# Two-layer hybrid trunk: gated mixing, recurrent scan, latent attention and FFN

A Trainium2 kernel in Tile, and a series of changes to it. Each change is traced through the code, then its result is given.

The kernel runs an even mixer, an FFN, an odd mixer with recurrent scans and latent attention, and a second FFN over 640 tokens kept as five 128-row tiles `ys`. Most weights stream through `want`, `load` and `prep`: a DMA on SP fills a raw tile, which is split into a high and a low float32r part so that `mm3` forms each product from three matmuls into PSUM. `act` and `dve` evict PSUM, `pool` takes part of the elementwise work, and generators in `back` are advanced by `tick` so that side chains interleave with the products. Every tile comes from a pool with a fixed number of slots, and the framework derives waits and slot releases from tile accesses, while SP issues its DMAs in the order written. The odd mixer parks `ys` in the DRAM tile `spill`, uses the same five slots for `zs` and `qt`, and reloads `ys` in the later part of attention.

## The inputs

The reference program's inputs, by name, type and shape:

~~~text
x_prompt: float32 [1, 128, 1024]
x_sample: float32 [1, 512, 1024]
cache_mla_ckv: float32 [1, 1, 256, 256]
cache_mla_krope: float32 [1, 1, 256, 32]
state_rglru: float32 [1, 1, 2, 512]
c: float32 [1, 1024]
c_ctx: float32 [1024]
w_mod: float32 [2, 1024, 6144]
b_mod: float32 [2, 6144]
ln1_g: float32 [2, 1024]
ln1_b: float32 [2, 1024]
ln2_g: float32 [2, 1024]
ln2_b: float32 [2, 1024]
even_w_in: float32 [1, 1024, 1536]
even_w_s: float32 [1, 4, 128, 128]
even_b_s: float32 [1, 4, 128]
even_w_pool: float32 [1, 4, 128, 128]
even_pool_scale: float32 [1, 512]
even_w_out: float32 [1, 1024, 1024]
odd_w_in: float32 [1, 1024, 1696]
rg_conv_w: float32 [1, 4, 512]
rg_conv_b: float32 [1, 512]
rg_w_a: float32 [1, 2, 8, 64, 64]
rg_b_a: float32 [1, 2, 512]
rg_w_x: float32 [1, 2, 8, 64, 64]
rg_b_x: float32 [1, 2, 512]
rg_lam: float32 [1, 2, 512]
mla_q_g: float32 [1, 384]
mla_kv_g: float32 [1, 256]
mla_w_uq: float32 [1, 384, 8, 96]
mla_w_uk: float32 [1, 256, 8, 64]
mla_w_uv: float32 [1, 256, 8, 64]
odd_w_out: float32 [1, 1024, 1024]
ffn_w_up: float32 [2, 1024, 5632]
ffn_conv_w: float32 [2, 3, 5632]
ffn_conv_b: float32 [2, 5632]
ffn_w_down: float32 [2, 2816, 1024]
~~~

## The kernel

This version passes the check below. Parts that the changes do not touch are left out, as marked.

~~~python
import math
from contextlib import ExitStack
import numpy as np
import concourse.bass as bass
import concourse.tile as tile
from concourse import mybir
from concourse.masks import make_identity
from concourse._compat import with_exitstack
F32 = mybir.dt.float32
F32R = mybir.dt.float32r
AF = mybir.ActivationFunctionType
ALU = mybir.AluOpType
AX = mybir.AxisListType
PSUM = bass.MemoryType.PSUM
DRAM = bass.MemoryType.DRAM
D = 1024
T = 642
LAT0 = 130
G = ((0, 258, 254), (258, 384, 512))
Z0 = 254
TOK = (0, 130, 258, 386, 514)
DFF = 2816
NP = 22
PIECES = (0, 4, 8, 12, 15, 18, 22)
NQ = len(PIECES) - 1
ALPHA = math.sqrt(2.0)
LN_EPS = 1e-5
RMS_EPS = 1e-6
ATTN_SCALE = 1.0 / math.sqrt(96.0)
V_FFN, V_PS, V_CW, V_CB, V_BA, V_BX, V_LAM, V_H0, V_QG, V_C, V_BM, V_LN, V_B0, V_N = 0, 352, 356, 372, 376, 384, 392, 400, 408, 411, 427, 523, 587, 603
def stream(i):
    return 0 if i == 0 else 1
@with_exitstack
def tile_hybrid_trunk(ctx, tc, xT, x, vecs, tabs, wm0, wm1, wmT, crow, grow, lnrow, bs, w_u, w_v, w_p, w_s, w_pool, w_eo,
                      w_xr, w_gr, w_qkv, w_rg, w_uq, w_uk, w_uv, w_oo, ckvT, krT, w_up, w_dn,
                      o_y, o_ckv, o_kr, o_st):
    ctx.enter_context(tc.manual_schedule(engines={mybir.EngineType.SP}))
    nc = tc.nc
    dve, act, pe, pool, sp = nc.vector, nc.scalar, nc.tensor, nc.gpsimd, nc.sync
    cpool = ctx.enter_context(tc.tile_pool(name="cpool", bufs=1))
    spool = ctx.enter_context(tc.tile_pool(name="spool", bufs=18))
    ypool = ctx.enter_context(tc.tile_pool(name="ypool", bufs=5))
    wpool = ctx.enter_context(tc.tile_pool(name="wpool", bufs=12))
    rpool = ctx.enter_context(tc.tile_pool(name="rpool", bufs=4))
    tpool = ctx.enter_context(tc.tile_pool(name="tpool", bufs=6))
    mpool = ctx.enter_context(tc.tile_pool(name="mpool", bufs=12))
    vpool = ctx.enter_context(tc.tile_pool(name="vpool", bufs=2))
    psA = ctx.enter_context(tc.tile_pool(name="psA", bufs=2, space=PSUM))
    psB = ctx.enter_context(tc.tile_pool(name="psB", bufs=4, space=PSUM))
    dpool = ctx.enter_context(tc.tile_pool(name="dpool", bufs=1, space=DRAM))
    uid = [0]
    def nm(s):
        uid[0] += 1
        return f"{s}_{uid[0]}"
    def S(shape, dt=F32):
        return spool.tile(shape, dt, tag="s", name=nm("s"))
    def W(shape, dt=F32):
        return wpool.tile(shape, dt, tag="w", name=nm("w"))
    def R(shape):
        return rpool.tile(shape, F32, tag="r", name=nm("r"))
    def Tm(shape, dt=F32):
        return tpool.tile(shape, dt, tag="t", name=nm("t"))
    def M(shape, dt=F32):
        return mpool.tile(shape, dt, tag="m", name=nm("m"))
    def Y(shape):
        return ypool.tile(shape, F32, tag="y", name=nm("y"))
    def V(shape):
        return vpool.tile(shape, F32, tag="v", name=nm("v"))
    def A():
        return psA.tile([128, 1024], F32, tag="A", name=nm("A"))
    def B():
        return psB.tile([128, 512], F32, tag="B", name=nm("B"))
    def f(ap):
        return ap.bitcast(F32)
    def split(hi, lo, src, hi_eng, lo_eng):
        if hi_eng is act:
            act.copy(hi, src)
        else:
            hi_eng.tensor_copy(hi, src)
        return lo_eng.tensor_tensor(lo, src, f(hi), ALU.subtract)
    queue = []
    ready = []
    loaded = []
    hold = [2]
    depth = [2]
    urgent = [True]
    def want(src, shape, scale=None, lo=None):
        queue.append((src, shape, scale, lo))
    def load():
        src, shape, scale, lo = queue.pop(0)
        raw = R(shape)
        sp.dma_start(raw, src)
        loaded.append((raw, shape, scale, lo))
    def prep(lo_eng=None, pin=False):
        if not loaded:
            load()
        raw, shape, scale, lo_ = loaded.pop(0)
        lo_eng = lo_eng or lo_
        if scale is not None:
            dve.tensor_scalar(raw, raw, scale, ATTN_SCALE, ALU.mult, ALU.mult)
        hi, lo = W(shape, F32R), W(shape, F32R)
        with tc.high_priority() if urgent[0] else ExitStack():
            i = split(hi, lo, raw, act, lo_eng or pool)
        if pin:
            tc.keep_in_program_order(i)
        ready.append((hi, lo))
    def pump():
        while len(ready) < 6 - hold[0] and (queue or loaded):
            if len(loaded) < depth[0] and queue:
                load()
            prep()
        while len(loaded) < depth[0] and queue:
            load()
    def take():
        if not ready:
            prep()
        u = ready.pop(0)
        return u
    def mm3(out, terms):
        n = len(terms)
        for i, (ah, al, bh, bl) in enumerate(terms):
            pe.matmul(out, ah, bh, start=i == 0, stop=False)
            pe.matmul(out, ah, bl, start=False, stop=False)
            pe.matmul(out, al, bh, start=False, stop=i == n - 1)
    def rstd_of(v, e):
        r = M([128, 1])
        pool.tensor_tensor(v, v, eps[:, e:e + 1], ALU.add)
        pool.tensor_tensor(r, v, eps[:, 2:3], ALU.pow)
        return r
    back = []
    def tick(n=1):
        for _ in range(n):
            while back:
                try:
                    next(back[0])
                    break
                except StopIteration:
                    back.pop(0)
    def drain(k=0):
        while len(back) > k:
            tick()
    cvec = cpool.tile([128, 16], F32, name="cvec")
    sp.dma_start(cvec, vecs[:, V_C:V_C + 16])
    vec = cpool.tile([128, V_N], F32, name="vec")
    ident = cpool.tile([128, 128], F32, name="ident")
    make_identity(nc, ident)
    tab = cpool.tile([128, 192], F32, name="tab")
    sc32 = cpool.tile([128, 8, 32], F32, name="sc32")
    pool.memset(sc32, 0.0)
    early = cpool.tile([128, 1], F32, name="early")
    act.activation(early, ident[:, 0:1], AF.Silu)
    act.activation(sc32[:, :, 0:2], cvec.rearrange("p (k s) -> p k s", s=2), AF.Silu)
    eps = cpool.tile([128, 3], F32, name="eps")
    for e, c in enumerate((LN_EPS, RMS_EPS, -0.5)):
        pool.memset(eps[:, e:e + 1], c)
    mc = [cpool.tile([128, 6, 2, 8], F32, name=f"mc{l}") for l in range(2)]
    scr = [[dpool.tile([2, D], F32, name=f"scr{l}_{i}") for i in range(6)] for l in range(2)]
    SA1, SB1, SG1, SA2, SB2, SG2 = range(6)
    def lnc(l, j):
        o = V_LN + (l * 4 + j) * 8
        return vec[:, o:o + 8].unsqueeze(1).to_broadcast([128, 2, 8])
    def bmc(l, m):
        o = V_BM + (l * 6 + m) * 8
        return vec[:, o:o + 8].unsqueeze(1).to_broadcast([128, 2, 8])
    def rows_out(l, items):
        n = len(items)
# ... lines 167 to 174 left out
        row = Tm([16 * n, 128])
        act.copy(row, ps[:16 * n, :128])
        for q, (i, ap) in enumerate(items):
            sp.dma_start(scr[l][i].rearrange("s (k f) -> (s k) f", f=128), row[16 * q:16 * q + 16, :])
    def finish_a(l):
        a, b, s = M([128, 2, 8]), M([128, 2, 8]), M([128, 2, 8])
        m = mc[l]
        dve.tensor_scalar(s, m[:, 1], 1.0, None, ALU.add)
        dve.tensor_tensor(a, s, lnc(l - 1, 2), ALU.mult)
        dve.tensor_tensor(b, s, lnc(l - 1, 3), ALU.mult)
        dve.tensor_tensor(b, b, m[:, 0], ALU.add)
        return rows_out(l, [(SA1, a), (SB1, b)])
    def finish_b(l):
        a, b, s = M([128, 2, 8]), M([128, 2, 8]), M([128, 2, 8])
        m = mc[l]
        dve.tensor_scalar(s, m[:, 4], 1.0, None, ALU.add)
        dve.tensor_tensor(a, s, lnc(l, 0), ALU.mult)
        dve.tensor_tensor(b, s, lnc(l, 1), ALU.mult)
        dve.tensor_tensor(b, b, m[:, 3], ALU.add)
        return rows_out(l, [(SA2, a), (SB2, b)])
    def mod_load(l, m, k, new):
        raw = new([128, D])
        sp.dma_start(raw, wmT[l, m * 8 + k])
        return raw
    def mod_cols(l, m, k, cb, raw):
        junk = Tm([128, D], mybir.dt.bfloat16)
        for s in range(2):
            op = dve.scalar_tensor_tensor(junk, raw, 1.0, cb[s], ALU.mult, ALU.mult, accum_out=mc[l][:, m, s, k:k + 1])
            if s == 0 and l == 1:
                tc.keep_in_program_order(op)
    def add_bm(l, m):
        dve.tensor_tensor(mc[l][:, m], mc[l][:, m], bmc(l, m), ALU.add)
    def mod_vec(l, ms, cb, new=R):
        todo = [(m, k) for m in ms for k in range(8)]
        raw = mod_load(l, *todo[0], new)
        yield
        for n, (m, k) in enumerate(todo):
            cur = raw
            if n + 1 < len(todo):
                raw = mod_load(l, *todo[n + 1], new)
            mod_cols(l, m, k, cb, cur)
            yield
# ... lines 217 to 229 left out
        def fetch(k):
            raws = [R([128, 2, 512]) for _ in range(2)]
            for h in range(2):
                sp.dma_start(raws[h], wm1[k, h])
            return raws
# ... lines 235 to 261 left out
    def bc_load(src):
        t = S([128, D])
        sp.dma_start(t, src.to_broadcast([128, D]))
        return t
    def mod_bc(l, i):
        return [bc_load(scr[l][i][s:s + 1]) for s in range(2)]
    def ln_row(l, j):
        return bc_load(lnrow[:, (l * 4 + j) * D:(l * 4 + j + 1) * D])
    def new_h():
        hi = [S([128, 2, T], F32R) for _ in range(4)]
        lo = [S([128, 2, T], F32R) for _ in range(4)]
        return hi, lo
    def pad_h(h):
        for t in h[0] + h[1]:
            pool.memset(f(t[:, :, 128:130]), 0.0)
    def hk(h, k, sl):
        return h[0][k // 2][:, k % 2, sl], h[1][k // 2][:, k % 2, sl]
    def group(u, h, out, g):
        s, n, c = G[g]
        mm3(out[:, c:c + n],
            [(u[0][:, k * 128:(k + 1) * 128], u[1][:, k * 128:(k + 1) * 128], *hk(h, k, slice(s, s + n))) for k in range(8)])
    def ntile(u, h, out):
        group(u, h, out, 0)
        group(u, h, out, 1)
# ... lines 286 to 324 left out
        def fast(self, i):
            return i == 4
# ... lines 327 to 336 left out
        def rows(self, i):
            if self.nxt is None:
                return self.gb
            return self.ab[stream(i)], self.bb[stream(i)]
# ... lines 341 to 401 left out
    kept = [dpool.tile([5, 128, D], F32, name=f"kept{l}") for l in range(2)]
    def residual(norm, now=True):
        pending[0] = norm.lazy(1, kept[norm.l]) if now else norm.lazy(2)
        if now:
            back.append(pending[0])
    def settle():
        if pending[0] is not None:
            for _ in pending[0]:
                pass
            pending[0] = None
    def accumulate(i, half, ps, gate, sums=None, raw=None):
        sl = slice(half * 512, half * 512 + 512)
        if raw is not None:
# ... lines 415 to 424 left out
        else:
            dve.scalar_tensor_tensor(ys[i][:, sl], t, 1.0, ys[i][:, sl], ALU.mult, ALU.add, accum_out=sums[half])
    def project(src, ks, wu, gate, norm=None, nxt=None, mid=None, ticks=1, raw=None):
        settle()
        for i in range(5):
# ... lines 430 to 470 left out
        def conv(ps, p, gv):
            z = ps[:, Z0:Z0 + T]
            t = Tm([128, T])
            o = V_FFN + ((l * NP + p) * 2 + gv) * 4
            w0, w1, w2, cb = (vec[:, o + q:o + q + 1] for q in range(4))
            act.activation(t, z, AF.Identity, bias=cb, scale=w1)
            dve.scalar_tensor_tensor(t[:, 1:], z[:, :T - 1], w0, t[:, 1:], ALU.mult, ALU.add)
            dve.scalar_tensor_tensor(t[:, :T - 1], z[:, 1:], w2, t[:, :T - 1], ALU.mult, ALU.add)
            if gv == 0:
                act.activation(t, t, AF.Silu)
            return t
# ... lines 482 to 493 left out
        def first():
            us = [take(), take()]
            ps = [A(), A()]
            group(us[0], h, ps[0], 0)
            yield
            group(us[1], h, ps[1], 0)
            yield
            ts_ = []
            for gv in range(2):
                group(us[gv], h, ps[gv], 1)
                ts_.append(conv(ps[gv], 0, gv))
            finish(0, *ts_)
# ... lines 506 to 516 left out
        def down(q, norm=None, nxt=None):
            n = PIECES[q + 1] - PIECES[q]
            hold[0] = 6
            wu = [take() for _ in range(n)]
            hold[0] = n
            pump()
            project(pieces[q], range(n), wu, gate, norm, nxt, raw=None if norm else (acc, q == 0))
        def merge():
            def fetch(i):
                r = R([128, D])
                sp.dma_start(r, kept[l][i])
                return r
# ... lines 529 to 540 left out
        def rest(make_norm, nxt_sub):
            for q in range(NQ):
                for p in range(max(PIECES[q], 1), PIECES[q + 1]):
                    if p == PIECES[NQ - 1]:
                        drain(1 - l)
                        gate.extend(mod_bc(l, SG2))
                    up(p)
                    if q and p == PIECES[q] + 1:
                        down(q - 1)
                        if q == NQ - 1:
                            back.insert(0, merge())
                            tick()
            drain()
            norm = make_norm()
            nxt = nxt_sub(norm.h) if nxt_sub else None
            down(NQ - 1, norm, nxt and nxt.start)
            if nxt is not None:
                next(nxt.start, None)
                residual(norm, l == 1)
            return nxt
        return first(), rest
    class Sub:
        def __init__(self, start, rest):
            self.start, self.rest = start, rest
    def out_proj(wo, ycat, gate, make_norm, nxt_sub, mid=None):
        for half in range(2):
            hold[0] = 6
            wu = [take() for _ in range(4)]
            hold[0] = 4
            pump()
            if half == 0:
                project(ycat, range(4), wu, gate, mid=mid, ticks=3)
            else:
                drain()
                norm = make_norm()
                nxt = nxt_sub(norm.h)
                pump()
                project(ycat, range(4, 8), wu, gate, norm, nxt.start)
                next(nxt.start, None)
                residual(norm)
        return nxt
    def even_first(cb):
# ... lines 583 to 595 left out
        def load_w(e):
            ts_ = [S([128, 4, 256]) for _ in range(2)]
            for q in range(2):
                sp.dma_start(ts_[q], wm0[e, q])
            wj.append(ts_)
        def load_x(e):
            t = Y([128, T])
            sp.dma_start(t, xT[e])
            xs.append(t)
# ... lines 605 to 608 left out
        b0 = cpool.tile([128, 8, 2], F32, name="b0")
        dve.tensor_copy(b0, vec[:, V_B0:V_B0 + 16].rearrange("p (e b) -> p e b", b=2))
        dve.tensor_scalar(b0[:, :, 1], b0[:, :, 1], 1.0, None, ALU.add)
        m0 = cpool.tile([128, 8, 2, 2], F32, name="m0")
# ... lines 613 to 648 left out
        def part(out, a, b, k):
            pe.matmul(out, a[0], b[0], start=k == 0, stop=False)
            pe.matmul(out, a[0], b[1], start=False, stop=False)
            pe.matmul(out, a[1], b[0], start=False, stop=k == 7)
# ... lines 653 to 657 left out
        def warm(n):
            for _ in range(n):
                pe.transpose(psv[0][:, 0:128], ident, ident)
# ... lines 661 to 694 left out
    def even_mixer(make_norm, nxt_sub):
# ... lines 696 to 702 left out
        def v_stats(i, ps):
            v = vt[i // 2][:, i % 2, :]
            act.activation(v, ps, AF.Gelu_apprx_tanh)
            st = M([128, 6])
            mv = M([128, 2])
            dve.bn_stats(st, v)
            dve.bn_aggr(mv, st)
            parts[i] = (v, mv, rstd_of(mv[:, 1:2], 0))
        def v_scale(i):
            v, mv, r = parts.pop(i)
            dve.tensor_scalar(v, v, mv[:, 0:1], r, ALU.subtract, ALU.mult)
        def u_out(n, ps):
            act.activation(us[n // 2][:, n % 2, :], ps[:, Z0:Z0 + T], AF.Gelu_apprx_tanh)
# ... lines 716 to 739 left out
        for n in range(2, 4):
# ... lines 741 to 748 left out
            else:
                wp = (W([128, 4, 128], F32R), W([128, 4, 128], F32R))
                split(wp[0], wp[1], wp_raw, act, pool)
            tick(2)
        back.append(mod_pe(0, (2, 4)))
        tick()
        ycat = ([None] * 4, [None] * 4)
        def gating(n):
# ... lines 757 to 763 left out
            t = Tm([128, T])
            pool.memset(t[:, 128:130], 0.0)
            dve.tensor_tensor(t[:, 0:128], ps[:, Z0:Z0 + 128], bsb[:, n, :], ALU.add)
            dve.tensor_tensor(t[:, LAT0:].rearrange("p (i t) -> p i t", i=4),
                              ps[:, Z0 + LAT0:Z0 + T].rearrange("p (i t) -> p i t", i=4),
                              bsb[:, n:n + 1, :].to_broadcast([128, 4, 128]), ALU.add)
            dve.tensor_tensor(t, t, us[n // 2][:, n % 2, :], ALU.mult)
            split(ycat[0][n // 2][:, n % 2, :], ycat[1][n // 2][:, n % 2, :], t, act, dve)
        PW = 672
        def pool_in(n, ps):
            pb = Tm([128, PW])
            for (a, b) in ((0, 8), (136, 152), (664, 672)):
                pool.memset(pb[:, a:b], 0.0)
            act.copy(pb[:, 8:136], ps[:, Z0:Z0 + 128])
            act.copy(pb[:, 152:664], ps[:, Z0 + LAT0:Z0 + T])
            return pb
        def pooled(n, pb):
# ... lines 781 to 793 left out
            q = Tm([128, T])
            pool.memset(q[:, 128:130], 0.0)
            dve.scalar_tensor_tensor(q[:, 0:128], cur[:, 8:136], 1.0 / w, pb[:, 8:136], ALU.mult, ALU.subtract)
            dve.scalar_tensor_tensor(q[:, LAT0:], cur[:, 152:664], 1.0 / w, pb[:, 152:664], ALU.mult, ALU.subtract)
            qs = S([128, 2, T], F32R)
            split(qs[:, 0, :], qs[:, 1, :], q, act, dve)
            return qs
        def pool_out(n, qs):
# ... lines 802 to 807 left out
            z = ps[:, Z0:Z0 + T]
            sc = vec[:, V_PS + n:V_PS + n + 1]
            yh, yl = ycat[0][2 + n // 2][:, n % 2, :], ycat[1][2 + n // 2][:, n % 2, :]
            act.activation(yh, z, AF.Identity, scale=sc)
            dve.scalar_tensor_tensor(yl, z, sc, f(yh), ALU.mult, ALU.subtract)
        qs = [None] * 4
        gating(0)
# ... lines 815 to 833 left out
        for i in range(5):
            ys[i] = Y([128, D])
            sp.dma_start(ys[i], x[i])
            act.mul(ys[i], ys[i], ALPHA)
        nxt = out_proj(w_eo, ycat, gate, make_norm, nxt_sub, lambda i: pool_out(3, qs[3]) if i == 2 else None)
        return nxt, cb
    def softplus_neg(lam):
# ... lines 841 to 843 left out
        dve.tensor_tensor(u, t, lam, ALU.max)
        act.activation(u, u, AF.Tanh, scale=1.0 / 32.0)
        dve.tensor_scalar(e, u, 1.0, None, ALU.add)
        dve.reciprocal(e, e)
# ... lines 848 to 859 left out
        dve.tensor_tensor(s, s, z, ALU.mult)
        dve.tensor_scalar(t, t, 0.0, None, ALU.max)
        dve.scalar_tensor_tensor(s, s, 2.0, t, ALU.mult, ALU.add)
        return s
    rg = cpool.tile([128, 24], F32, name="rg")
    hb = cpool.tile([128, 16], F32, name="hb")
    def rg_consts():
        yield
        s = softplus_neg(vec[:, V_LAM:V_LAM + 8])
        dve.tensor_scalar(rg[:, 0:8], s, -2.0, None, ALU.mult)
        dve.tensor_scalar(rg[:, 8:16], s, -4.0, None, ALU.mult)
        dve.tensor_scalar(hb, vec[:, V_BA:V_BA + 16], 0.5, None, ALU.mult)
    def odd_mixer(h):
        for c in range(3):
            want(w_xr[c], [128, D])
        want(w_rg[0], [128, 4, 128])
        want(w_xr[3], [128, D])
        want(w_rg[1], [128, 4, 128])
        for g in range(2):
            for a, b in ((0, 3), (3, 6), (6, 8)):
                want(w_qkv[g][:, a:b, :], [128, b - a, 336], None, dve if g or a == 0 else None)
            if g == 0:
                want(w_rg[2], [128, 4, 128])
                want(w_rg[3], [128, 4, 128])
        for c in range(4):
            want(w_gr[c], [128, D], None, dve if c < 2 else None)
        want(w_uv, [128, 2, 512])
        for k in range(3):
            want(w_uq[k], [128, 768], vec[:, V_QG + k:V_QG + k + 1])
        want(w_uk, [128, 2, 512], None, dve)
        for k in range(8):
            want(w_oo[k], [128, D], None, dve if k >= 3 and k != 5 else None)
        stt = cpool.tile([128, 2, 4], F32, name="stt")
        hsum = []
        xcs = [None] * 4
        xss = [None] * 4
        def conv(c, ps):
            z = ps[:, Z0:Z0 + T]
            xc = Tm([128, T])
            cw = [vec[:, V_CW + 4 * c + j:V_CW + 4 * c + j + 1] for j in range(4)]
            act.activation(xc, z, AF.Identity, bias=vec[:, V_CB + c:V_CB + c + 1], scale=cw[1])
            dve.scalar_tensor_tensor(xc[:, 1:], z[:, :T - 1], cw[0], xc[:, 1:], ALU.mult, ALU.add)
            dve.scalar_tensor_tensor(xc[:, :T - 1], z[:, 1:], cw[2], xc[:, :T - 1], ALU.mult, ALU.add)
            dve.scalar_tensor_tensor(xc[:, :T - 2], z[:, 2:], cw[3], xc[:, :T - 2], ALU.mult, ALU.add)
            xs = S([128, 2, T], F32R)
            split(xs[:, 0, :], xs[:, 1, :], xc, act, dve)
            xcs[c], xss[c] = xc, xs
        def first():
            us = [take(), take()]
            ps = [A(), A()]
            group(us[0], h, ps[0], 0)
            yield
            group(us[1], h, ps[1], 0)
            yield
            for c in range(2):
                group(us[c], h, ps[c], 1)
                conv(c, ps[c])
        def gates(c):
            gw = take()
            pump()
            tr, ti = S([128, 2, T]), S([128, 2, T])
            for d in range(2):
                for w in range(2):
                    ps = A()
                    for (s_, n_, c_) in G:
                        mm3(ps[:, c_:c_ + n_], [(gw[0][:, 2 * d + w, :], gw[1][:, 2 * d + w, :], xss[c][:, 0, s_:s_ + n_], xss[c][:, 1, s_:s_ + n_])])
                    b = hb[:, 8 * w + 4 * d + c:8 * w + 4 * d + c + 1]
                    with tc.high_priority():
                        act.activation((ti if w else tr)[:, d, :], ps[:, Z0:Z0 + T], AF.Tanh, bias=b, scale=0.5)
            back.append(rg_chain(c, xcs[c], tr, ti))
            tick()
        def rg_chain(c, xc, tr, ti):
            th, m = S([128, 2, T]), S([128, 2, T])
            for d in range(2):
                k2 = rg[:, 4 * d + c:4 * d + c + 1]
                k4 = rg[:, 8 + 4 * d + c:8 + 4 * d + c + 1]
                act.activation(th[:, d, :], tr[:, d, :], AF.Tanh, bias=k2, scale=k2)
                act.activation(tr[:, d, :], tr[:, d, :], AF.Exp, bias=k4, scale=k4)
            yield
            dve.tensor_scalar(tr, tr, 0.5, 0.5, ALU.mult, ALU.add)
            dve.scalar_tensor_tensor(m, th, 1.0, tr, ALU.subtract, ALU.mult)
            yield
            dve.scalar_tensor_tensor(tr, m, 2.0, tr, ALU.add, ALU.mult)
            for d in range(2):
                dve.scalar_tensor_tensor(ti[:, d, :], ti[:, d, :], 1.0, xc, ALU.add, ALU.mult)
            yield
            dve.scalar_tensor_tensor(m, th, 1.0, tr, ALU.add, ALU.mult)
            act.activation(th, th, AF.Sqrt, scale=-1.0)
            pool.tensor_tensor(ti, ti, tr, ALU.mult)
            pool.memset(m[:, :, 128:130], 0.0)
            yield
            pool.tensor_tensor(ti, ti, th, ALU.mult)
            pool.memset(ti[:, :, 128:130], 0.0)
            pool.tensor_copy(ti[:, 0, 129:130], vec[:, V_H0 + c:V_H0 + c + 1])
            yield
            yield
            dve.tensor_tensor_scan(tr[:, 0, :], m[:, 0, :], ti[:, 0, :], 0.0, ALU.mult, ALU.add)
            dve.tensor_tensor_scan(tr[:, 1, ::-1], m[:, 1, ::-1], ti[:, 1, ::-1], vec[:, V_H0 + 4 + c:V_H0 + 5 + c], ALU.mult, ALU.add)
            yield
            pool.tensor_copy(stt[:, 0, c:c + 1], tr[:, 0, 127:128])
            pool.tensor_copy(stt[:, 1, c:c + 1], tr[:, 1, 0:1])
            if c % 2 == 0:
                hsum.append(S([128, 2, T]))
            dve.tensor_tensor(hsum[c // 2][:, c % 2, :], tr[:, 0, :], tr[:, 1, :], ALU.add)
            yield
        def rest(make_norm, nxt_sub):
            spill = dpool.tile([5, 128, D], F32, name="spill")
            for i in range(5):
                sp.dma_start(spill[i], ys[i])
            kvgb = cpool.tile([128, 256], F32, name="kvgb")
            sp.dma_start(kvgb, grow.to_broadcast([128, 256]))
            for c in range(2, 4):
                hold[0] = 2
                u = take()
                pump()
                ps = A()
                ntile(u, h, ps)
                tick(3)
                conv(c, ps)
                gates(c - 2)
                tick(2)
            krt = S([32, 896])
            sp.dma_start(krt[:, 128:384], krT)
            ckh = [vpool.tile([128, 896], F32R, tag="v", name=nm("v")) for _ in range(2)]
            ckl = [W([128, 896], F32R) for _ in range(2)]
            raw = R([128, 2, 256])
            sp.dma_start(raw, ckvT)
            for k in range(2):
                split(ckh[k][:, 128:384], ckl[k][:, 128:384], raw[:, k, :], act, pool)
            zs = [Y([128, 672]) for _ in range(5)]
            def qkv(g, i, qu):
                c = slice(TOK[i], TOK[i] + 128)
                ps = B()
                mm3(ps[:, :336], [(*hk(h, k, c), qu[k // 3][0][:, k % 3, :], qu[k // 3][1][:, k % 3, :]) for k in range(8)])
                with tc.high_priority():
                    act.copy(zs[i][:, g * 336:g * 336 + 336], ps[:, :336])
            rr = {}
            def kv_chain(i):
                z = zs[i]
                ss = M([128, 1])
                jk = Tm([128, 256])
                act.activation(jk, z[:, 0:256], AF.Square, scale=1.0 / 16.0, accum_out=ss)
                rr[i] = rstd_of(ss, 1)
                kr = z[:, 256:288]
                if i == 0:
                    sp.dma_start(o_kr, kr)
                else:
                    rope(kr, i - 1, 1)
            def kv_scale(i):
                z = zs[i]
                dve.scalar_tensor_tensor(z[:, 0:256], z[:, 0:256], rr[i], kvgb, ALU.mult, ALU.mult)
                if i == 0:
                    sp.dma_start(o_ckv, z[:, 0:256])
            def kv_turn(i):
                z = zs[i]
                ps = B()
                for k in range(2):
                    pe.transpose(ps[:, k * 128:(k + 1) * 128], z[:, k * 128:k * 128 + 128], ident)
                pe.transpose(ps[:32, 256:384], z[:, 256:288], ident)
                ck = slice(0, 128) if i == 0 else slice(256 + 128 * i, 384 + 128 * i)
                for k in range(2):
                    split(ckh[k][:, ck], ckl[k][:, ck], ps[:, k * 128:(k + 1) * 128], act, dve)
                act.copy(krt[:, ck], ps[:32, 256:384])
            def q_chain(i):
                z = zs[i]
                ss = M([128, 1])
                jk = Tm([128, 384])
                act.activation(jk, z[:, 288:672], AF.Square, scale=1.0 / math.sqrt(384.0), accum_out=ss)
                rr[i] = rstd_of(ss, 1)
            def q_scale(i):
                z = zs[i]
                dve.tensor_scalar(z[:, 288:672], z[:, 288:672], rr[i], None, ALU.mult)
            qlh = [None] * 2
            qll = [None] * 2
            def q_turn(i):
                z = zs[i]
                ps = B()
                for k in range(3):
                    pe.transpose(ps[:, k * 128:(k + 1) * 128], z[:, 288 + k * 128:416 + k * 128], ident)
                p3 = ps.rearrange("p (k t) -> p k t", t=128)
                cq = slice(i * 128, i * 128 + 128)
                split(qlh[0][:, :, cq], qll[0][:, :, cq], p3[:, 0:2, :], act, dve)
                split(qlh[1][:, :, cq], qll[1][:, :, cq], p3[:, 2:3, :], act, dve)
            hold[0] = 6
            qu = [take() for _ in range(3)]
            for i in range(5):
                if i == 3:
                    hold[0] = 4
                    pump()
                qkv(0, i, qu)
                if i:
                    kv_scale(i - 1)
                kv_chain(i)
                tick()
                if i in (1, 3):
                    hold[0] = 4
                    gates(2 + i // 2)
                tick(2)
            hold[0] = 6
            qu = [take() for _ in range(3)]
            for i in range(5):
                if i == 2:
                    hold[0] = 4
                    pump()
                qkv(1, i, qu)
                if i == 0:
                    kv_scale(4)
                else:
                    q_scale(i - 1)
                q_chain(i)
                kv_turn(i)
                tick(2)
            q_scale(4)
            drain()
            sp.dma_start(o_st, stt.rearrange("p d c -> p (d c)"))
            for t in (qlh, qll):
                t[0], t[1] = S([128, 2, 640], F32R), S([128, 1, 640], F32R)
            ycat = ([], [])
            hold[0] = 4
            for c in range(4):
                if c % 2 == 0:
                    ycat[0].append(S([128, 2, T], F32R))
                    ycat[1].append(S([128, 2, T], F32R))
                u = take()
                pump()
                ps = A()
                ntile(u, h, ps)
                g = Tm([128, T])
                act.activation(g, ps[:, Z0:Z0 + T], AF.Gelu_apprx_tanh)
                dve.tensor_tensor(g, g, hsum[c // 2][:, c % 2, :], ALU.mult)
                split(ycat[0][c // 2][:, c % 2, :], ycat[1][c // 2][:, c % 2, :], g, act, dve)
                q_turn(c)
            q_turn(4)
            uv = take()
            krs = [S([32, 896], F32R) for _ in range(2)]
            split(krs[0], krs[1], krt, act, pool)
            depth[0] = 0
            hold[0] = 3
# ... lines 1098 to 1101 left out
            for j in range(7):
                ps = B()
                mm3(ps, [(ckh[k][:, j * 128:(j + 1) * 128], ckl[k][:, j * 128:(j + 1) * 128], uv[0][:, k, :], uv[1][:, k, :]) for k in range(2)])
                if j % 2 == 0:
                    dve.tensor_copy(vt[j // 2][:, j % 2, :], ps)
                else:
                    act.copy(vt[j // 2][:, j % 2, :], ps)
            uq = [take() for _ in range(3)]
            qt = []
            for i in range(5):
                cq = slice(i * 128, i * 128 + 128)
                q = Y([128, 768])
                for g in range(2):
                    ps = B()
                    mm3(ps[:, :384], [(qlh[k // 2][:, k % 2, cq], qll[k // 2][:, k % 2, cq], uq[k][0][:, g * 384:g * 384 + 384], uq[k][1][:, g * 384:g * 384 + 384]) for k in range(3)])
                    act.copy(q[:, g * 384:g * 384 + 384], ps[:, :384])
                if i:
                    rope(q, i - 1, 8, dve if i > 2 else pool)
                qt.append(q)
            uk = take()
            kts = [[[W([96, 896], F32R) for _ in range(2)] for _ in range(1 + hh)] for hh in range(2)]
            for kt, e in zip(kts[0] + kts[1], ((dve, act), (dve, act), (dve, act))):
                for q in range(2):
                    (e[q].copy if e[q] is act else e[q].tensor_copy)(kt[q][64:96, :], krs[q])
            def kt_of(j, hh):
                return kts[hh][j % (1 + hh)]
            qTs = [None] * 4
            def front_q(j):
                hi, lo = S([96, 2, 640], F32R), S([96, 2, 640], F32R)
                for hh in range(2):
                    hd = 2 * j + hh
                    for (a, b) in ((0, 3), (3, 5)):
                        ps = B()
                        for i in range(a, b):
                            pe.transpose(ps[:96, (i - a) * 128:(i - a + 1) * 128], qt[i][:, hd * 96:(hd + 1) * 96], ident)
                        split(hi[:, hh, a * 128:b * 128], lo[:, hh, a * 128:b * 128], ps[:96, :(b - a) * 128], act, dve)
                qTs[j] = (hi, lo)
            def front_k(j):
                ps = A()
                for (s_, n_) in ((0, 384), (384, 512)):
                    mm3(ps[:, 128 + s_:128 + s_ + n_],
                        [(uk[0][:, k, j * 128:(j + 1) * 128], uk[1][:, k, j * 128:(j + 1) * 128], ckh[k][:, s_:s_ + n_], ckl[k][:, s_:s_ + n_]) for k in range(2)])
                for hh in range(2):
                    kt = kt_of(j, hh)
                    split(kt[0][0:64, :], kt[1][0:64, :], ps[64 * hh:64 * hh + 64, 128:1024], act, dve)
            def score(j, hh, i, n0, n1, out):
                q = (qTs[j][0][:, hh, i * 128:(i + 1) * 128], qTs[j][1][:, hh, i * 128:(i + 1) * 128])
                kt = kt_of(j, hh)
                mm3(out, [(q[0], q[1], kt[0][:, n0:n1], kt[1][:, n0:n1])])
# ... lines 1151 to 1168 left out
            def pscale(p, sm, n):
                rc = M([128, 1])
                dve.reciprocal(rc, sm)
                dve.tensor_scalar(p[:, :n], p[:, :n], rc, None, ALU.mult)
            def pturn(i, p):
                t6 = S([128, 6, 128])
                for (a, b) in ((0, 1),) if i == 0 else ((0, 4), (4, 6)):
                    ps = B()
                    for k in range(a, b):
                        pe.transpose(ps[:, (k - a) * 128:(k - a + 1) * 128], p[:, k * 128:(k + 1) * 128], ident)
                    src = ps[:, :(b - a) * 128].rearrange("p (k t) -> p k t", t=128)
                    if a:
                        dve.tensor_copy(t6[:, a:b, :], src)
                    else:
                        act.copy(t6[:, a:b, :], src)
                return t6
            pvs = {}
            def pv(j, i, ta, tb):
# ... lines 1187 to 1197 left out
                if i in (0, 4):
                    yh, yl = ycat[0][2 + j // 2][:, j % 2, :], ycat[1][2 + j // 2][:, j % 2, :]
                    if i == 0:
                        split(yh[:, 0:128], yl[:, 0:128], out[:, :128], act, dve)
                    else:
                        split(yh[:, LAT0:], yl[:, LAT0:], out, act, dve)
            ORDER = ((0, 0), (0, 1), (0, 2), (0, 3), (1, 0), (1, 1), (0, 4), (1, 2), (1, 3), (1, 4))
            front_k(0)
# ... lines 1206 to 1209 left out
            for n in range(len(steps) + 3):
                if n < len(steps):
                    j, hh, i = steps[n]
                    if (hh, i) == (0, 0) and j % 2 == 0:
                        for t in ycat:
                            t.append(S([128, 2, T], F32R))
                            pool.memset(f(t[-1][:, :, 128:130]), 0.0)
                    probs[n] = scores(j, hh, i)
                    if (hh, i) == (0, 4) and j < 3:
# ... lines 1219 to 1225 left out
                    elif j == 2 and (hh, i) == (1, 3):
                        for q in range(5):
                            ys[q] = Y([128, D])
                            sp.dma_start(ys[q], spill[q])
                        back.append(pending[0])
                        tick()
                    if j == 3:
                        tick(1)
                if 1 <= n <= len(steps):
                    pscale(*probs[n - 1])
                if n >= 3:
                    j, hh, i = steps[n - 3]
                    if hh == 1:
                        pv(j, i, turned.pop((j, 0, i)), turned.pop((j, 1, i)))
                if 2 <= n < len(steps) + 2:
                    key = steps[n - 2]
                    turned[key] = pturn(key[2], probs.pop(n - 2)[0])
            depth[0] = 2
            return out_proj(w_oo, ycat, mod_bc(1, SG1), make_norm, nxt_sub)
        return first(), rest
    def rope(xt, i, nh, eng=None):
        eng = eng or pool
        cos = tab[:, 64 + i * 16:80 + i * 16]
        sin = tab[:, 128 + i * 16:144 + i * 16]
        if nh == 1:
            x1, x2 = xt[:, 0::2], xt[:, 1::2]
            sh = [128, 16]
        else:
            xr = xt.rearrange("p (h e) -> p h e", h=nh)
            x1, x2 = xr[:, :, 64:96:2], xr[:, :, 65:96:2]
            sh = [128, nh, 16]
            cos = cos.unsqueeze(1).to_broadcast(sh)
            sin = sin.unsqueeze(1).to_broadcast(sh)
        t = Tm([128, 4, nh, 16])
        a, b, c, e = (t[:, q] if nh > 1 else t[:, q, 0] for q in range(4))
        eng.tensor_tensor(a, x1, cos, ALU.mult)
        eng.tensor_tensor(b, x2, sin, ALU.mult)
        eng.tensor_tensor(c, x1, sin, ALU.mult)
        eng.tensor_tensor(e, x2, cos, ALU.mult)
        eng.tensor_tensor(x1, a, b, ALU.subtract)
        eng.tensor_tensor(x2, c, e, ALU.add)
    def sub(maker, *args):
        return lambda h: Sub(*maker(*args, h))
    def later(*gens):
        for g in gens:
            yield from g
# ... lines 1272 to 1282 left out
_INS = ["xT", "x", "vecs", "tabs", "wm0", "wm1", "wmT", "crow", "grow", "lnrow", "bs", "w_u", "w_v", "w_p", "w_s", "w_pool", "w_eo",
        "w_xr", "w_gr", "w_qkv", "w_rg", "w_uq", "w_uk", "w_uv", "w_oo", "ckvT", "krT", "w_up", "w_dn"]
_OUTS = [("o_y", (5, 128, D)), ("o_ckv", (128, 256)), ("o_kr", (128, 32)), ("o_st", (128, 8))]
def _tables():
# ... lines 1287 to 1295 left out
    col = np.tile(np.arange(64, dtype=np.float32), 8)
# ... lines 1297 to 1299 left out
def _arrays(a):
    def feat(v):
        v = v.reshape(-1, 128)
        return v.T
    def ntiles(w):
        k, n = w.shape
        return w.reshape(k // 128, 128, n // 128, 128).transpose(2, 1, 0, 3).reshape(n // 128, 128, k)
    out = {}
# ... lines 1308 to 1346 left out
    out["w_xr"] = ntiles(wi[:, 0:512])
    out["w_gr"] = ntiles(wi[:, 512:1024])
    wq = np.concatenate([wi[:, 1408:1696], wi[:, 1024:1408]], axis=1)
    out["w_qkv"] = wq.reshape(8, 128, 2, 336).transpose(2, 1, 0, 3)
# ... lines 1351 to 1356 left out
    out["w_rg"] = rg
    out["w_uq"] = a["mla_w_uq"][0].reshape(3, 128, 768)
    out["w_uk"] = a["mla_w_uk"][0].reshape(2, 128, 512).transpose(1, 0, 2)
    out["w_uv"] = a["mla_w_uv"][0].reshape(2, 128, 512).transpose(1, 0, 2)
    out["w_oo"] = a["odd_w_out"][0].reshape(8, 128, D)
    out["ckvT"] = a["cache_mla_ckv"][0, 0].T.reshape(2, 128, 256).transpose(1, 0, 2)
    out["krT"] = a["cache_mla_krope"][0, 0].T
    out["w_up"] = np.stack([ntiles(a["ffn_w_up"][l]).reshape(2, NP, 128, D).transpose(1, 0, 2, 3).reshape(2 * NP, 128, D) for l in range(2)])
    out["w_dn"] = a["ffn_w_down"].reshape(2, NP, 128, D)
    return out
def kernel(**inputs):
# ... lines 1368 to 1372 left out
    for name in _INS:
        a = np.ascontiguousarray(src[name])
        arrays[f"in_{name}_dram"] = a
        args.append(nc.dram_tensor(f"in_{name}_dram", a.shape, mybir.dt.from_np(a.dtype), kind="ExternalInput").ap())
    for name, shape in _OUTS:
        args.append(nc.dram_tensor(name, shape, F32, kind="ExternalOutput").ap())
    with tile.TileContext(nc) as tc:
        tile_hybrid_trunk(tc, *args)
    res = _run(nc, [arrays], core_ids=[0]).results[0]
    y = np.asarray(res["o_y"]).reshape(640, D)
    st = np.asarray(res["o_st"]).reshape(128, 2, 4).transpose(1, 2, 0).reshape(1, 1, 2, 512)
    return (y[:128].reshape(1, 128, D), y[128:].reshape(1, 512, D),
            np.asarray(res["o_ckv"]).reshape(1, 1, 128, 256), np.asarray(res["o_kr"]).reshape(1, 1, 128, 32), st)
~~~

## The check

Each version is built for the chip and then run in the instruction-level simulator with its race detector on. The run must end, and the outputs must be finite and agree with the reference within bounds. A version can fail by a data race (a PSUM bank conflict among them), a semaphore race, a deadlock, NaN or inf, wrong values, a read of memory that it has not written, or a refusal by the build. The simulator fills memory that was never written with NaN and refuses most reads of bytes that still belong to an earlier tile. Tile gives a tile its slot at its first write; tiles of one tag take their slots in the order in which the code first writes them, while other ready work may be reordered; a deadlock over slots is found when the kernel is built.

## Change 1, to the kernel above

~~~diff
--- before.py
+++ after.py
@@ -96,9 +96,12 @@
             load()
         raw, shape, scale, lo_ = loaded.pop(0)
         lo_eng = lo_eng or lo_
+        hi, lo = W(shape, F32R), W(shape, F32R)
         if scale is not None:
-            dve.tensor_scalar(raw, raw, scale, ATTN_SCALE, ALU.mult, ALU.mult)
-        hi, lo = W(shape, F32R), W(shape, F32R)
+            act.activation(hi, raw, AF.Identity, scale=scale)
+            dve.scalar_tensor_tensor(lo, raw, scale, f(hi), ALU.mult, ALU.subtract)
+            ready.append((hi, lo))
+            return
         with tc.high_priority() if urgent[0] else ExitStack():
             i = split(hi, lo, raw, act, lo_eng or pool)
         if pin:
@@ -869,6 +872,8 @@
         dve.tensor_scalar(rg[:, 0:8], s, -2.0, None, ALU.mult)
         dve.tensor_scalar(rg[:, 8:16], s, -4.0, None, ALU.mult)
         dve.tensor_scalar(hb, vec[:, V_BA:V_BA + 16], 0.5, None, ALU.mult)
+        dve.tensor_scalar(qgs, vec[:, V_QG:V_QG + 3], ATTN_SCALE, None, ALU.mult)
+    qgs = cpool.tile([128, 3], F32, name="qgs")
     def odd_mixer(h):
         for c in range(3):
             want(w_xr[c], [128, D])
@@ -885,7 +890,7 @@
             want(w_gr[c], [128, D], None, dve if c < 2 else None)
         want(w_uv, [128, 2, 512])
         for k in range(3):
-            want(w_uq[k], [128, 768], vec[:, V_QG + k:V_QG + k + 1])
+            want(w_uq[k], [128, 768], qgs[:, k:k + 1])
         want(w_uk, [128, 2, 512], None, dve)
         for k in range(8):
             want(w_oo[k], [128, D], None, dve if k >= 3 and k != 5 else None)
@@ -945,10 +950,10 @@
             yield
             dve.scalar_tensor_tensor(m, th, 1.0, tr, ALU.add, ALU.mult)
             act.activation(th, th, AF.Sqrt, scale=-1.0)
-            pool.tensor_tensor(ti, ti, tr, ALU.mult)
+            dve.tensor_tensor(ti, ti, tr, ALU.mult)
             pool.memset(m[:, :, 128:130], 0.0)
             yield
-            pool.tensor_tensor(ti, ti, th, ALU.mult)
+            dve.tensor_tensor(ti, ti, th, ALU.mult)
             pool.memset(ti[:, :, 128:130], 0.0)
             pool.tensor_copy(ti[:, 0, 129:130], vec[:, V_H0 + c:V_H0 + c + 1])
             yield
@@ -964,8 +969,6 @@
             yield
         def rest(make_norm, nxt_sub):
             spill = dpool.tile([5, 128, D], F32, name="spill")
-            for i in range(5):
-                sp.dma_start(spill[i], ys[i])
             kvgb = cpool.tile([128, 256], F32, name="kvgb")
             sp.dma_start(kvgb, grow.to_broadcast([128, 256]))
             for c in range(2, 4):
@@ -978,14 +981,8 @@
                 conv(c, ps)
                 gates(c - 2)
                 tick(2)
-            krt = S([32, 896])
-            sp.dma_start(krt[:, 128:384], krT)
-            ckh = [vpool.tile([128, 896], F32R, tag="v", name=nm("v")) for _ in range(2)]
-            ckl = [W([128, 896], F32R) for _ in range(2)]
-            raw = R([128, 2, 256])
-            sp.dma_start(raw, ckvT)
-            for k in range(2):
-                split(ckh[k][:, 128:384], ckl[k][:, 128:384], raw[:, k, :], act, pool)
+            for i in range(5):
+                sp.dma_start(spill[i], ys[i])
             zs = [Y([128, 672]) for _ in range(5)]
             def qkv(g, i, qu):
                 c = slice(TOK[i], TOK[i] + 128)
@@ -1001,15 +998,11 @@
                 act.activation(jk, z[:, 0:256], AF.Square, scale=1.0 / 16.0, accum_out=ss)
                 rr[i] = rstd_of(ss, 1)
                 kr = z[:, 256:288]
-                if i == 0:
-                    sp.dma_start(o_kr, kr)
-                else:
+                if i:
                     rope(kr, i - 1, 1)
             def kv_scale(i):
                 z = zs[i]
                 dve.scalar_tensor_tensor(z[:, 0:256], z[:, 0:256], rr[i], kvgb, ALU.mult, ALU.mult)
-                if i == 0:
-                    sp.dma_start(o_ckv, z[:, 0:256])
             def kv_turn(i):
                 z = zs[i]
                 ps = B()
@@ -1046,6 +1039,9 @@
                 if i == 3:
                     hold[0] = 4
                     pump()
+                    raw = R([128, 3, 256])
+                    sp.dma_start(raw[:, 0:2, :], ckvT)
+                    sp.dma_start(raw[0:32, 2, :], krT)
                 qkv(0, i, qu)
                 if i:
                     kv_scale(i - 1)
@@ -1057,6 +1053,12 @@
                 tick(2)
             hold[0] = 6
             qu = [take() for _ in range(3)]
+            krt = S([32, 896])
+            act.copy(krt[:, 128:384], raw[0:32, 2, :])
+            ckh = [vpool.tile([128, 896], F32R, tag="v", name=nm("v")) for _ in range(2)]
+            ckl = [W([128, 896], F32R) for _ in range(2)]
+            for k in range(2):
+                split(ckh[k][:, 128:384], ckl[k][:, 128:384], raw[:, k, :], act, pool)
             for i in range(5):
                 if i == 2:
                     hold[0] = 4
@@ -1070,8 +1072,9 @@
                 kv_turn(i)
                 tick(2)
             q_scale(4)
+            sp.dma_start(o_kr, zs[0][:, 256:288])
+            sp.dma_start(o_ckv, zs[0][:, 0:256])
             drain()
-            sp.dma_start(o_st, stt.rearrange("p d c -> p (d c)"))
             for t in (qlh, qll):
                 t[0], t[1] = S([128, 2, 640], F32R), S([128, 1, 640], F32R)
             ycat = ([], [])
@@ -1241,6 +1244,7 @@
                     key = steps[n - 2]
                     turned[key] = pturn(key[2], probs.pop(n - 2)[0])
             depth[0] = 2
+            sp.dma_start(o_st, stt.rearrange("p d c -> p (d c)"))
             return out_proj(w_oo, ycat, mod_bc(1, SG1), make_norm, nxt_sub)
         return first(), rest
     def rope(xt, i, nh, eng=None):
~~~

The change scales `w_uq` inside `prep` through `qgs`, moves two `ti` products from `pool` to `dve`, and shifts the cache loads, the `spill` stores and the `o_kr`, `o_ckv` and `o_st` stores later. Two things are to be checked: whether `raw` and the `krt`, `ckh` and `ckl` tiles obtain and release slots without a circular wait, and whether `spill` receives `ys` unmodified before `zs` takes those slots.

`rpool` has 4 slots. At `i == 3`, `pump()` leaves two units in `loaded`, so `raw` is a third tile; its readers are `act.copy(krt[:, 128:384], raw[0:32, 2, :])` and two `split` calls. By the lines shown, when `krt` is first written 14 `spool` tiles are live (8 of `h`, 2 of `hsum`, 4 of the last `rg_chain`), so it is the 15th of 18. `ckl` takes `wpool` slots that the `qkv(0, i, qu)` weights free, and those products read nothing from this block. `ckh` asks for its two `vpool` slots after the readers of earlier holders. Every wait points at earlier work.

Between the old and new place of `sp.dma_start(spill[i], ys[i])`, the loop's `tick` advances `rg_chain`, which writes `tr`, `ti`, `th`, `m`, `stt` and `hsum`, never `ys`. The five `ys` tiles fill the 5 `ypool` slots, so each `zs[i]` is first written only after a store has read its `ys` tile.

`qgs` holds the gain times `ATTN_SCALE`, so `w_uq` carries that factor once.

Verdict: it passes the check.

Result: the version passed the check.

## Change 2, on top of change 1

~~~diff
--- before.py
+++ after.py
@@ -887,8 +887,8 @@
                 want(w_rg[2], [128, 4, 128])
                 want(w_rg[3], [128, 4, 128])
         for c in range(4):
-            want(w_gr[c], [128, D], None, dve if c < 2 else None)
-        want(w_uv, [128, 2, 512])
+            want(w_gr[c], [128, D], None, dve)
+        want(w_uv, [128, 2, 512], None, dve)
         for k in range(3):
             want(w_uq[k], [128, 768], qgs[:, k:k + 1])
         want(w_uk, [128, 2, 512], None, dve)
@@ -1019,9 +1019,6 @@
                 jk = Tm([128, 384])
                 act.activation(jk, z[:, 288:672], AF.Square, scale=1.0 / math.sqrt(384.0), accum_out=ss)
                 rr[i] = rstd_of(ss, 1)
-            def q_scale(i):
-                z = zs[i]
-                dve.tensor_scalar(z[:, 288:672], z[:, 288:672], rr[i], None, ALU.mult)
             qlh = [None] * 2
             qll = [None] * 2
             def q_turn(i):
@@ -1066,12 +1063,9 @@
                 qkv(1, i, qu)
                 if i == 0:
                     kv_scale(4)
-                else:
-                    q_scale(i - 1)
                 q_chain(i)
                 kv_turn(i)
                 tick(2)
-            q_scale(4)
             sp.dma_start(o_kr, zs[0][:, 256:288])
             sp.dma_start(o_ckv, zs[0][:, 0:256])
             drain()
@@ -1117,7 +1111,7 @@
                 for g in range(2):
                     ps = B()
                     mm3(ps[:, :384], [(qlh[k // 2][:, k % 2, cq], qll[k // 2][:, k % 2, cq], uq[k][0][:, g * 384:g * 384 + 384], uq[k][1][:, g * 384:g * 384 + 384]) for k in range(3)])
-                    act.copy(q[:, g * 384:g * 384 + 384], ps[:, :384])
+                    act.activation(q[:, g * 384:g * 384 + 384], ps[:, :384], AF.Identity, scale=rr[i])
                 if i:
                     rope(q, i - 1, 8, dve if i > 2 else pool)
                 qt.append(q)
~~~

The change drops `q_scale`, applies `rr[i]` when the `w_uq` product leaves PSUM, and sends the low parts of `w_gr` and `w_uv` to `dve`. Two things are to be checked: whether `rr[i]` still holds the query factor in a live `mpool` slot at that activation, and whether scaling after the product equals scaling the query columns of `zs` before it.

In the second `qkv` loop, `kv_scale(4)` runs at `i == 0`, before `q_chain(0)`; it is the last reader of a key factor. Each `q_chain(i)` then binds `rr[i]` to a new `M([128, 1])` from `rstd_of`, so after the loop all five entries are query factors. `mpool` has 12 slots. Each `ss` ends when `rstd_of` has read it, so five slots stay occupied, and a tile keeps its slot until its last access, here `act.activation(q[:, g * 384:g * 384 + 384], ps[:, :384], AF.Identity, scale=rr[i])`. The factor is live and is the query one.

`q_turn(i)` transposes columns 288 to 671 of `zs[i]`, so in the `w_uq` product the stationary operand has the tokens of tile `i` as columns and `ps` has them as partitions. The Trainium skill's page "ScalarE: Activation LUTs" allows a `[128,1]` per-partition scale. A factor constant along a row commutes with the sum over 384 features, and `rope` follows the eviction. The factor is applied once, and `ATTN_SCALE` still comes from `qgs`.

Verdict: it passes the check.

Result: the version passed the check.

## Change 3, on top of change 1

~~~diff
--- before.py
+++ after.py
@@ -1072,9 +1072,8 @@
                 kv_turn(i)
                 tick(2)
             q_scale(4)
-            sp.dma_start(o_kr, zs[0][:, 256:288])
-            sp.dma_start(o_ckv, zs[0][:, 0:256])
             drain()
+            sp.dma_start(o_st, stt.rearrange("p d c -> p (d c)"))
             for t in (qlh, qll):
                 t[0], t[1] = S([128, 2, 640], F32R), S([128, 1, 640], F32R)
             ycat = ([], [])
@@ -1244,7 +1243,6 @@
                     key = steps[n - 2]
                     turned[key] = pturn(key[2], probs.pop(n - 2)[0])
             depth[0] = 2
-            sp.dma_start(o_st, stt.rearrange("p d c -> p (d c)"))
             return out_proj(w_oo, ycat, mod_bc(1, SG1), make_norm, nxt_sub)
         return first(), rest
     def rope(xt, i, nh, eng=None):
~~~

The change removes the `o_kr` and `o_ckv` stores that followed `q_scale(4)` and moves the `o_st` store from before `out_proj` to just after `drain()`. Two things are to be checked: whether every output in `_OUTS` is stored somewhere in the kernel, and whether `rg_chain` has written all of `stt` when the `o_st` store is issued.

`_OUTS` names `o_y`, `o_ckv`, `o_kr` and `o_st`. The version it starts from has already taken `sp.dma_start(o_kr, kr)` out of `kv_chain` and `sp.dma_start(o_ckv, z[:, 0:256])` out of `kv_scale`. It carries the data instead with `sp.dma_start(o_kr, zs[0][:, 256:288])` and `sp.dma_start(o_ckv, zs[0][:, 0:256])` after `q_scale(4)`. The diff deletes this pair. `zs[0]` is still computed: `kv_scale(0)` scales columns 0 to 255, and `kv_turn(0)` transposes columns 0 to 287 into `ckh`, `ckl` and `krt`. The attention inputs are therefore intact, but the rows themselves end in SBUF, and their slot passes on to a `qt` tile.

`stt` has 8 columns. Four `gates` calls append four `rg_chain` generators, and each writes `stt[:, 0, c:c + 1]` and `stt[:, 1, c:c + 1]`. `drain()` loops until `back` is empty, so all eight writes precede the moved `o_st` store, which waits on them as a reader of `stt`.

The states are sound. `o_kr` and `o_ckv` are left as memory never written, which the simulator holds as NaN.

Verdict: it produces NaN or inf.

Result: the version produced NaN or inf.

~~~text
output 0 (1, 128, 1024): relative error 2.842e-05 (under 2e-2 is asked for); farthest at (0, 67, 854): 2.331327199935913 for 2.332491874694824
output 1 (1, 512, 1024): relative error 6.021e-05 (under 2e-2 is asked for); farthest at (0, 158, 897): 0.8547301888465881 for 0.8480995297431946
output 2 (1, 1, 128, 256): relative error nan (under 2e-2 is asked for); farthest at (0, 0, 0, 0): nan for 1.4938304424285889; 32768 of 32768 elements are not finite
output 3 (1, 1, 128, 32): relative error nan (under 2e-2 is asked for); farthest at (0, 0, 0, 0): nan for 0.11443182826042175; 4096 of 4096 elements are not finite
output 4 (1, 1, 2, 512): relative error 8.402e-07 (under 2e-2 is asked for); farthest at (0, 0, 0, 343): -6.576346397399902 for -6.57635498046875
~~~

## Change 4, to the kernel above

~~~diff
--- before.py
+++ after.py
@@ -96,9 +96,12 @@
             load()
         raw, shape, scale, lo_ = loaded.pop(0)
         lo_eng = lo_eng or lo_
+        hi, lo = W(shape, F32R), W(shape, F32R)
         if scale is not None:
-            dve.tensor_scalar(raw, raw, scale, ATTN_SCALE, ALU.mult, ALU.mult)
-        hi, lo = W(shape, F32R), W(shape, F32R)
+            act.activation(hi, raw, AF.Identity, scale=scale)
+            dve.scalar_tensor_tensor(lo, raw, scale, f(hi), ALU.mult, ALU.subtract)
+            ready.append((hi, lo))
+            return
         with tc.high_priority() if urgent[0] else ExitStack():
             i = split(hi, lo, raw, act, lo_eng or pool)
         if pin:
~~~

The change makes `prep` produce `hi` and `lo` of a scaled weight directly from `raw` with one activation and one `scalar_tensor_tensor`, then return early. Two things are to be checked: whether `hi` plus `lo` carries every factor the `w_uq` weights need, `ATTN_SCALE` included, and whether the early return leaves `ready` and the `wpool` slots in the order `take` expects.

In the kernel, `dve.tensor_scalar(raw, raw, scale, ATTN_SCALE, ALU.mult, ALU.mult)` multiplies a scaled weight by two factors before the split. `odd_mixer` queues the three `w_uq` units with `vec[:, V_QG + k:V_QG + k + 1]`, which is the gain column alone. The new lines write `hi` as `raw` times `scale`, rounded to float32r, and `lo` as `raw` times `scale` minus `hi`. Their sum is `raw` times the gain. `ATTN_SCALE`, 1/sqrt(96), has left the product, while every line after `prep` is unchanged.

The early return comes after `hi, lo = W(shape, F32R), W(shape, F32R)` and after `ready.append((hi, lo))`. Each unit still takes two of the 12 `wpool` slots in queue order, and `take` pops from the front of `ready`. The skipped `pin` branch is off by default. The order holds.

The queries, and with them the attention logits, are thus sqrt(96), or 9.80, times those of the kernel. The softmax is far too sharp, the attention half of `ycat` is wrong, and the error passes through `out_proj` into `o_y`.

Verdict: it gives wrong values.

Result: the version gave wrong values.

~~~text
output 0 (1, 128, 1024): relative error 2.051e-02 (under 2e-2 is asked for); farthest at (0, 98, 27): 0.9963534474372864 for 0.46733376383781433
output 1 (1, 512, 1024): relative error 9.622e-03 (under 2e-2 is asked for); farthest at (0, 259, 826): 2.377256393432617 for 1.7322907447814941
output 2 (1, 1, 128, 256): relative error 7.506e-07 (under 2e-2 is asked for); farthest at (0, 0, 123, 98): 9.354864120483398 for 9.354853630065918
output 3 (1, 1, 128, 32): relative error 7.631e-07 (under 2e-2 is asked for); farthest at (0, 0, 57, 22): -3.4264931678771973 for -3.4264965057373047
output 4 (1, 1, 2, 512): relative error 8.402e-07 (under 2e-2 is asked for); farthest at (0, 0, 0, 343): -6.576346397399902 for -6.57635498046875
~~~

## Change 5, to the kernel above

~~~diff
--- before.py
+++ after.py
@@ -1064,14 +1064,12 @@
                 qkv(1, i, qu)
                 if i == 0:
                     kv_scale(4)
-                else:
-                    q_scale(i - 1)
                 q_chain(i)
                 kv_turn(i)
                 tick(2)
-            q_scale(4)
+            sp.dma_start(o_kr, zs[0][:, 256:288])
+            sp.dma_start(o_ckv, zs[0][:, 0:256])
             drain()
-            sp.dma_start(o_st, stt.rearrange("p d c -> p (d c)"))
             for t in (qlh, qll):
                 t[0], t[1] = S([128, 2, 640], F32R), S([128, 1, 640], F32R)
             ycat = ([], [])
~~~

The change removes both `q_scale` calls and the `o_st` store after `drain()`, and adds stores of `o_kr` and `o_ckv` from `zs[0]` before it. Two things are to be checked: whether the query columns of `zs` receive the factor `rr[i]` before the scores are formed, and whether `stt` reaches `o_st` by some store.

`q_chain(i)` sets `rr[i]` from the squares of `z[:, 288:672]`, and `q_scale(i)` was the line that multiplied those columns by it. With both calls gone, `q_turn(i)` transposes the unscaled columns, and `act.copy(q[:, g * 384:g * 384 + 384], ps[:, :384])` evicts the product without a factor. The queries lack their normalisation. This is a fault of value in the attention branch: finite columns stay finite.

`rg_chain` writes the eight columns of `stt` with `pool.tensor_copy`, and `drain()` finishes all four chains. The kernel carried them out with `sp.dma_start(o_st, stt.rearrange("p d c -> p (d c)"))`, directly after that `drain()`. The diff deletes the line, and the two stores it adds read `zs[0]` and write `o_kr` and `o_ckv`. `stt` holds the right states in SBUF, but they do not reach DRAM.

`o_st` thus remains memory never written, which the simulator holds as NaN. The check first asks that outputs be finite, so this decides whatever size the query error has.

Verdict: it produces NaN or inf.

Result: the version produced NaN or inf.

~~~text
output 0 (1, 128, 1024): relative error 1.089e-03 (under 2e-2 is asked for); farthest at (0, 1, 985): -0.6549941897392273 for -0.690278172492981
output 1 (1, 512, 1024): relative error 1.041e-03 (under 2e-2 is asked for); farthest at (0, 497, 975): 1.2743825912475586 for 1.1550326347351074
output 2 (1, 1, 128, 256): relative error 7.506e-07 (under 2e-2 is asked for); farthest at (0, 0, 123, 98): 9.354864120483398 for 9.354853630065918
output 3 (1, 1, 128, 32): relative error 7.631e-07 (under 2e-2 is asked for); farthest at (0, 0, 57, 22): -3.4264931678771973 for -3.4264965057373047
output 4 (1, 1, 2, 512): relative error nan (under 2e-2 is asked for); farthest at (0, 0, 0, 0): nan for 0.10249640047550201; 1024 of 1024 elements are not finite
~~~

## Change 6, on top of change 2

~~~diff
--- before.py
+++ after.py
@@ -96,12 +96,9 @@
             load()
         raw, shape, scale, lo_ = loaded.pop(0)
         lo_eng = lo_eng or lo_
+        if scale is not None:
+            dve.tensor_scalar(raw, raw, scale, ATTN_SCALE, ALU.mult, ALU.mult)
         hi, lo = W(shape, F32R), W(shape, F32R)
-        if scale is not None:
-            act.activation(hi, raw, AF.Identity, scale=scale)
-            dve.scalar_tensor_tensor(lo, raw, scale, f(hi), ALU.mult, ALU.subtract)
-            ready.append((hi, lo))
-            return
         with tc.high_priority() if urgent[0] else ExitStack():
             i = split(hi, lo, raw, act, lo_eng or pool)
         if pin:
~~~

The change returns `prep` to scaling `raw` in place on `dve` by `scale` and `ATTN_SCALE` before the common `split`, while `odd_mixer` still passes columns of `qgs`. Two things are to be checked: whether `ATTN_SCALE` enters the `w_uq` weights exactly once, and whether `split` reads `raw` only after the in-place scaling has finished.

In the version it starts from, `rg_consts` writes `qgs` as `vec[:, V_QG:V_QG + 3]` times `ATTN_SCALE`, and `odd_mixer` queues each `w_uq[k]` with `qgs[:, k:k + 1]`. Its `prep` multiplied by `scale` alone. The restored line `dve.tensor_scalar(raw, raw, scale, ATTN_SCALE, ALU.mult, ALU.mult)` multiplies by `scale` and again by `ATTN_SCALE`. Each weight becomes `raw` times the gain times 1/sqrt(96) times 1/sqrt(96), so the constant enters as 1/96.

For `split`, `act.copy(hi, src)` and the subtraction both read `raw` after `dve` has written it. The framework records that write, so both readers wait for it, and `tc.high_priority()` does not remove a dependency. `hi` plus `lo` is a faithful split of the doubly scaled value, so this place holds.

At eviction `scale=rr[i]` applies the query factor once, which does not restore the constant. The logits are sqrt(96), or 9.80, times too small. The softmax is flattened towards an average over the keys, and the wrong attention columns of `ycat` go through `out_proj` into `o_y`.

Verdict: it gives wrong values.

Result: the version gave wrong values.

~~~text
output 0 (1, 128, 1024): relative error 4.322e-02 (under 2e-2 is asked for); farthest at (0, 57, 27): -1.109981656074524 for -0.27767041325569153
output 1 (1, 512, 1024): relative error 3.938e-02 (under 2e-2 is asked for); farthest at (0, 89, 542): -0.3151124119758606 for 0.9049718379974365
output 2 (1, 1, 128, 256): relative error 7.506e-07 (under 2e-2 is asked for); farthest at (0, 0, 123, 98): 9.354864120483398 for 9.354853630065918
output 3 (1, 1, 128, 32): relative error 7.631e-07 (under 2e-2 is asked for); farthest at (0, 0, 57, 22): -3.4264931678771973 for -3.4264965057373047
output 4 (1, 1, 2, 512): relative error 8.402e-07 (under 2e-2 is asked for); farthest at (0, 0, 0, 343): -6.576346397399902 for -6.57635498046875
~~~

## Change 7, on top of change 2

~~~diff
--- before.py
+++ after.py
@@ -950,10 +950,10 @@
             yield
             dve.scalar_tensor_tensor(m, th, 1.0, tr, ALU.add, ALU.mult)
             act.activation(th, th, AF.Sqrt, scale=-1.0)
-            dve.tensor_tensor(ti, ti, tr, ALU.mult)
+            pool.tensor_tensor(ti, ti, tr, ALU.mult)
             pool.memset(m[:, :, 128:130], 0.0)
             yield
-            dve.tensor_tensor(ti, ti, th, ALU.mult)
+            pool.tensor_tensor(ti, ti, th, ALU.mult)
             pool.memset(ti[:, :, 128:130], 0.0)
             pool.tensor_copy(ti[:, 0, 129:130], vec[:, V_H0 + c:V_H0 + c + 1])
             yield
@@ -969,6 +969,8 @@
             yield
         def rest(make_norm, nxt_sub):
             spill = dpool.tile([5, 128, D], F32, name="spill")
+            for i in range(5):
+                sp.dma_start(spill[i], ys[i])
             kvgb = cpool.tile([128, 256], F32, name="kvgb")
             sp.dma_start(kvgb, grow.to_broadcast([128, 256]))
             for c in range(2, 4):
~~~

The change returns the two `ti` products in `rg_chain` to `pool` and adds stores of `ys` into `spill` at the start of `rest`, beside the later ones. Two things are to be checked: whether both sets of stores leave `spill` with the same unmodified `ys`, and whether the `pool` products on `ti` are ordered before the `memset`, the copy and the scans.

`rest` now issues five stores of `ys` into `spill` at its start and five after the loop over `c`. The loop runs `take`, `pump`, `ntile`, `conv`, `gates` and `tick`; the chain that `gates` appends writes `tr`, `ti`, `th`, `m`, `stt` and `hsum`. The preceding FFN's `residual(norm, l == 1)` has `l` equal to 0, so `pending[0]` stays out of `back` until `ys` has been reloaded. Both stores carry identical rows, the framework orders accesses to `spill`, and a `zs` tile takes a `ypool` slot only after both stores have read the `ys` tile in it.

The two products, `pool.memset(ti[:, :, 128:130], 0.0)` and `pool.tensor_copy(ti[:, 0, 129:130], ...)` all sit on `pool` and cover the same 128 partitions. The framework tracks the accesses to `ti` and derives the waits between these `pool` instructions too, so they stay in the order written. `th` comes from `act`, and `tr` and the first value of `ti` from `dve`, all SBUF tiles with tracked writes. The `dve` scans read `ti`, so they wait for the last `pool` write.

Verdict: it passes the check.

Result: the version passed the check.
